# A change to a kernel

A Trainium2 kernel in raw Bass. Each change is traced through the code before it is run; then its result is given, and at the end why.

## The inputs

From the reference program:

~~~python
D_MODEL = 1024
BATCH = 1
SEQ = 256
DEPTH = 1
D_FF = 2816
PLE_DIM = 256
HG_HEADS = 4
HG_KDIM = 128
HG_VDIM = 128
HG_FDIM = HG_HEADS * HG_KDIM
HG_WIDTH = HG_HEADS * HG_VDIM
CHUNK = 64
MLA_HEADS = 4
Q_LORA = 256
KV_LORA = 128
NOPE_DIM = 128
ROPE_DIM = 64
V_DIM = 128
QK_DIM = NOPE_DIM + ROPE_DIM
MLA_WIDTH = MLA_HEADS * V_DIM
QBLOCK = 128
ROPE_THETA = 10000.0
MIX_WIDTH = HG_WIDTH + MLA_WIDTH
IN_SIZES = (HG_FDIM, HG_FDIM, HG_WIDTH, HG_WIDTH, Q_LORA, KV_LORA, ROPE_DIM)
IN_WIDTH = sum(IN_SIZES)
EPS = 1e-6
POOL_GROUPS = 4
POOL_WINDOWS = (2, 4, 8, 16)
POOL_GROUP_W = 128
POOL_W = POOL_GROUPS * POOL_GROUP_W
POOL_OUT_GROUP_W = D_MODEL // POOL_GROUPS
ATTN_HEADS = 16
HEAD_DIM = 64
ATTN_W = ATTN_HEADS * HEAD_DIM
Q_BLOCK = 128
N_BRANCH = 2
IN_W = POOL_W + 3 * ATTN_W + ATTN_HEADS + N_BRANCH * D_MODEL
PEER_HEADS = 8
N_KEYS = 128
N_EXPERTS = N_KEYS * N_KEYS
PEER_HALF = 128
PEER_KEY_DIM = 2 * PEER_HALF
PEER_TOPK = 16
TOK_CHUNK = 128
N_MOD = 6
def setup_inputs(seed=0):
    out = dict(first_inputs(seed))
    for name, value in second_inputs(seed + 1).items():
        if name != "x":
            out[name + "_2"] = value
    return out
def setup_inputs(seed=0):
    import zlib
    import numpy as np
    out = dict(_drawn_inputs(seed))
    spreads = {}
    factors = {'ln_ffn1': 4.16,
     'ln_mix': 2.889,
     'hg_out_norm': 4.942,
     'q_a_norm': 8.0,
     'kv_a_norm': 7.815,
     'ln_ffn2': 5.098,
     'ln_ple': 64.0,
     'norm1_g_2': 4.739,
     'pool_scale_2': 6.008,
     'norm2_g_2': 31.832,
     'final_g_2': 7.905}
    for name, (base, spread) in spreads.items():
        noise = np.random.default_rng([zlib.crc32(name.encode()), seed]).standard_normal(out[name].shape)
        drawn = base * np.exp(spread * noise) if base else spread * noise
        out[name] = __import__('jax').numpy.asarray(drawn.astype(out[name].dtype))
    for name, factor in factors.items():
        out[name] = (out[name] * factor).astype(out[name].dtype)
    return out
~~~

## The kernel

This version passes the check below. Parts that the changes do not touch are left out, as marked.

~~~python
from contextlib import ExitStack
import numpy as np
import concourse.bass as bass
from concourse import mybir
P = 128
T = 256
TB = T // P
D = 1024
C = D // P
FF = 2816
FC = FF // P
FB = FF // T
HH = 4
ROPE = 64
QK = 128 + ROPE
# ... lines 16 to 25 left out
BANKS = 4
# ... lines 27 to 81 left out
    at, out = 0, {}
# ... lines 83 to 93 left out
class Chain:
    def __init__(self, eng, sem, apart):
        self.eng, self.sem, self.waited, self.n, self.turn = eng, sem, apart, 0, 0
    def __call__(self, ins, apart=False):
        self.n += 1
        ins.then_inc(self.sem, 1)
# ... lines 100 to 109 left out
def program(nc, a, out):
    with ExitStack() as ctx:
        sems = {}
        def S(name):
            if name not in sems:
                sems[name] = ctx.enter_context(nc.semaphore(name))
            return sems[name]
        def sb(name, shape, dt=F32):
            return ctx.enter_context(nc.sbuf_tensor(name, shape, dt))
        ps = ctx.enter_context(nc.psum_tensor("ps", [P, 8, 512], F32))
        ring = sb("ring", [P, RAW, SLOT])
        vec = sb("vec", [P, N_VEC])
        con = sb("con", [P, N_CON])
        small = sb("small", [P, N_SMALL])
        keys = sb("keys", [P, 2 * PH, P])
        wf = sb("wf", [P, C, 96])
        lev_mask = sb("lev_mask", [P, LEVELS + 1, P], I32)
        inv_count = sb("inv_count", [P, 4, T])
        h = sb("h", [P, C, T])
        sq = sb("sq", [P, C, T])
        ones = sb("ones", [P, P])
        zeros = sb("zeros", [P, P])
# ... lines 132 to 138 stand in the diff
        lb = sb("lb", [P, 8, HH])
        cos = sb("cos", [ROPE, T])
        sin = sb("sin", [ROPE, T])
        with nc.sbuf_tensor("rows_w", [P, 4, 2 * D], F32) as rows_w:
            pass
        whi = sb("whi", [P, TILES, TILE], F32R)
        wlo = sb("wlo", [P, TILES, TILE], F32R)
        with nc.sbuf_tensor("rows_x", [P, 2, 2 * D], F32) as rows_x:
            pass
        nh = sb("nh", [P, C, T], F32R)
        nl = sb("nl", [P, C, T], F32R)
        with nc.sbuf_tensor("arena", [P, ARENA], F32) as arena:
            pass
        gh = sb("gh", [P, FC, T], F32R)
        gl = sb("gl", [P, FC, T], F32R)
# ... lines 154 to 162 left out
        def V(name, j=0, n=1):
            lo = VEC[name][0] + j
            return vec[:, lo:lo + n]
# ... lines 166 to 168 left out
        ident = K("ident")
# ... lines 170 to 187 left out
        hg, ho = heads(m["g"], HH), heads(m["o"], HH)
        csq, osq, ostd = sq[:, 0:3, :], sq[:, 0:HH, :], sq[:, HH:C, :]
        cq, cqn = heads(m["cq"], 3), heads(m["cqn"], 3)
# ... lines 191 to 199 left out
        ga, gb, o2 = heads(s["ga"], C), heads(s["gb"], C), sq
        at = 0
# ... lines 202 to 318 left out
        def _(pe):
            mm = nc.tensor.matmul
            def bank(n, turn=0):
                if n >= BANKS:
                    pe.wait_ge(S("banks_freed"), turn + (n - BANKS + 1))
# ... lines 324 to 328 left out
            def features(n, turn=0, split_at=None, between=None):
                r = bank(n, turn)
                for t in range(2):
# ... lines 332 to 344 left out
                    if between and t == 0:
                        between()
            def tokens(n):
                r = bank(n)
# ... lines 349 to 353 left out
                for b in range(TB):
                    for k in range(C):
                        cols = slice(b * P, (b + 1) * P)
# ... lines 357 to 361 left out
            def modulation(n, turn=0):
                pe.wait_ge(S("mod_summed"), turn + (n + MOD_RING))
                for j in range(2 * MOD_RING):
                    to = ps[:, 7, 2 * n + j:2 * n + j + 1] if isinstance(turn, int) else \
                        ps[:, 7, bass.ds(turn * 2 + (2 * n + j), 1)]
                    last = mm(to, mod_sum[:, j // 2, (j % 2) * P:(j % 2 + 1) * P], ones[:, 0:1], start=True, stop=True)
                last.then_inc(S("mod_read"), 1)
# ... lines 369 to 381 stand in the diff
                for j in range(1, 4):
                    features(n + j)
                with pe.Fori(1, turns) as i:
                    for j in range(4):
                        features(n + j, i * 4)
                        if j == 1:
                            modulation(mod - MOD_RING, i * 2)
# ... lines 389 to 391 left out
                for j in range(C):
                    r = bank(first + j)
# ... lines 394 to 407 left out
                    if j == 0:
                        modulation(mod + (turns - 1) * MOD_RING)
                    if j == 6:
                        modulation(mod + turns * MOD_RING)
                    if j >= 2:
# ... lines 413 to 424 stand in the diff
                    if extra:
                        extra(j)
# ... lines 427 to 431 left out
                square_sum(m, C - 2)
                square_sum(m, C - 1)
# ... lines 434 to 446 stand in the diff
            def values(n, value, probs):
                pe.wait_ge(S("probs_ready"), n + 1)
                for hd in range(4):
                    nc.tensor.transpose(ps[:, 5, hd * P:(hd + 1) * P], probs[:, hd * P:(hd + 1) * P], ident)
                for b in range(TB):
                    for hd in range(4):
                        at = 512 + hd * T + b * P
                        last = nc.tensor.transpose(ps[:, 6 + b, hd * P:(hd + 1) * P], probs[:, at:at + P], ident)
# ... lines 455 to 458 left out
                for hd in range(4):
                    last = value(hd)
                last.then_inc(S("attended"), 1)
            pe.wait_ge(S("constants"), 2)
            keep_busy(36, bank=5)
# ... lines 464 to 470 stand in the diff
                if n == 0:
                    pe.wait_ge(S("std_ready"), 2)
                else:
                    pe.wait_ge(S("level_read"), n)
                for hd in range(HH):
                    for b in range(TB):
                        at = slice(b * P, (b + 1) * P)
# ... lines 478 to 480 left out
            def latent(n):
                if 2 <= n <= 10:
                    pe.wait_ge(S("latent_copied"), n - 1)
# ... lines 484 to 498 stand in the diff
                        last = mm(to[0:width, j, :], w_q_up[:, k, hd * QK + off:hd * QK + off + width],
                                  cqn[:, k, :], start=(k == 0), stop=(k == 1))
                last.then_inc(S("latent_ready"), 1)
            def k_up(n):
                to = latent(n)
                if n == 5:
                    pe.wait_ge(S("latent_normed"), 2)
                for j in range(2):
                    last = mm(to[:, j, :], w_kv_up[:, (n - 5) * 2 + j, 0:P], cqn[:, 2, :], start=True, stop=True)
                last.then_inc(S("latent_ready"), 1)
            def v_up(n):
                to = latent(n)
                b = n - 7
                mm(to.rearrange("p t n -> p (t n)"), cqn[:, 2, b * P:(b + 1) * P], w_kv_up[:, :, P:2 * P],
                   start=True, stop=True).then_inc(S("latent_ready"), 1)
            def swapped(n):
                to = latent(n)
                j = (n - 9) * 2
                if n == 9:
                    pe.wait_ge(S("latent_copied"), 9)
                if n == 11:
                    pe.wait_ge(S("rotated"), 1)
                width = min(2, HH + 1 - j) * T
                mm(to.rearrange("p t n -> p (t n)")[0:ROPE, 0:width], K("swap", ROPE),
                   xr[0:ROPE, j:j + width // T, :], start=True, stop=True).then_inc(S("latent_ready"), 1)
# ... lines 524 to 529 left out
            features(S_IN + 5)
            level(1, hqf, hk)
            tokens(S_IN + 6)
# ... lines 533 to 538 stand in the diff
            features(S_IN + 8)
            k_up(5)
# ... lines 541 to 549 left out
            keep_busy(4, bank=3)
            level(6, hqf, hk)
            swapped(11)
            keep_busy(8, bank=3)
            level(7, hqf, hk)
            keep_busy(10, bank=3)
            pe.wait_ge(S("level_operands"), LEVELS + 2)
            pe.wait_ge(S("level_read"), LEVELS + 1)
            for hd in range(HH):
# ... lines 559 to 562 left out
            for hd in range(HH):
                to = ps[:, hd // 2, (hd % 2) * T:(hd % 2 + 1) * T]
                cols = slice(hd * P, (hd + 1) * P)
                mm(to[:, 0:P], hv[:, 0, cols], scT[:, hd, 0, :], start=True, stop=True)
                mm(to[:, P:T], hv[:, 1, cols], scT[:, hd, 1, :], start=True, stop=False)
                last = mm(to[:, P:T], hv[:, 0, cols], sc7[:, hd, :], start=False, stop=True)
# ... lines 569 to 577 stand in the diff
                return mm(to, rot[0:ROPE, hd, at], rot[0:ROPE, HH, 0:upto], start=False, stop=True)
            def mla_value(hd):
                to = ps[:, 5 + hd // 2, (hd % 2) * T:(hd % 2 + 1) * T]
                pt = m["prT"]
                cols = slice(hd * P, (hd + 1) * P)
                mm(to[:, 0:P], va[:, 0, cols], pt[:, cols], start=True, stop=True)
# ... lines 584 to 591 stand in the diff
            pe.wait_ge(S("hg_gated"), 1)
            residual(S_OUT, 2, 2)
# ... lines 594 to 605 left out
            def forget():
                pe.wait_ge(S("shifted"), C)
                pe.wait_ge(S("ple_added"), 4)
                for k in range(C):
                    last = mm(ps[0:96, 5, 0:T], wf[:, k, :], sq[:, k, :], start=(k == 0), stop=(k == C - 1))
                last.then_inc(S("forget_ready"), 1)
            for base, step in ((S_IN2, features), (S_IN2 + 4, features), (S_IN2 + 8, tokens)):
                for j in range(4):
                    if base == S_IN2 and j == 0:
                        step(base, split_at=5)
# ... lines 616 to 621 stand in the diff
                    head = 4 * group + hd
                    return mm(to, qp[:, head, b * P:(b + 1) * P], kp[:, head, 0:(b + 1) * P], start=True, stop=True)
                return score
            def fa_value(group):
                def value(hd):
                    head = 4 * group + hd
                    rows = slice((hd % 2) * AD, (hd % 2 + 1) * AD)
                    to = ps[rows, 4, (hd // 2) * T:(hd // 2 + 1) * T]
                    pt, cols = s["prT"], slice(head * AD, (head + 1) * AD)
# ... lines 631 to 634 left out
                return value
            pe.wait_ge(S("decay_rows"), 4)
            pe.wait_ge(S("banks_freed"), S_IN2 + 12)
            slot = S_IN2 + 12
            rest = attention(1, fa_score(0), fa_value(0), s["pr"])
            for group in range(4):
                for j in range(2):
                    features(slot)
                    slot += 1
                pe.wait_ge(S("attended_read"), group + 1)
                keep_busy(12, bank=4)
                rest()
                if group < 3:
                    rest = attention(group + 2, fa_score(group + 1), fa_value(group + 1), s["pr"])
# ... lines 649 to 701 left out
            for b in range(4):
                mm(ps[:, 4 + b, :], zeros[:, :], zeros[:, :].unsqueeze(1).to_broadcast([P, 4, P]), start=True, stop=False,
                   skip_group_check=True)
# ... lines 705 to 710 left out
            def weigh(g):
# ... lines 712 to 717 left out
                mm(ps[:, acc + 1, :], diagonal(g), rows[:, D + 512:2 * D], start=False, stop=False,
                   skip_group_check=True).then_inc(S("weighed"), 1)
# ... lines 720 to 722 left out
        def _(act):
# ... lines 724 to 729 left out
            def square(m, c):
# ... lines 731 to 736 left out
                if m:
                    act.wait_ge(S("sum_ready"), m)
                scale = coef[:, 3 * C + c:3 * C + c + 1] if m == 4 else 1.0
                fn(sq[:, c, :], h[:, c, :], ACT.Square, scale=scale).then_inc(S("squared"), 1)
            def plain_square(c):
# ... lines 742 to 748 stand in the diff
                    act.wait_ge(S("scaled"), k * C + c + 1)
                    fn(nh[:, c, :], sq[:, c, :], ACT.Identity, bias=mod[:, first + c:first + c + 1]
                       ).then_inc(S("high_x"), 1)
                act.wait_ge(S("low_x"), (6 + 2 * k) * C)
                for c in range(C):
                    fn(sq[:, c, :], sq[:, c, :], ACT.Identity, bias=mod[:, first + c:first + c + 1]
                       ).then_inc(S("shifted"), 1)
            def high(tile, turn=0):
                slot = tile // 2
                if tile % 2 == 0:
                    act.wait_ge(S(f"landed{slot % RAW}"), turn * (16 // RAW) + 16 * (slot // RAW + 1))
# ... lines 760 to 762 left out
                fn(whi[:, tile % TILES, :], ring[:, slot % RAW, at:at + TILE], ACT.Copy).then_inc(S("high_w"), 1)
# ... lines 764 to 770 left out
            def high_x(c, x=sq):
# ... lines 772 to 788 left out
            def sines():
                act.wait_ge(S("angle"), 1)
                own(fn(sin[:, :], ang[:, 0, :], ACT.Sin))
                fn(cos[:, :], ang[:, 0, :], ACT.Sin, scale=0.5).then_inc(S("sines"), 1)
            def gate(n, b, before, turn=0):
# ... lines 794 to 796 left out
                fn(silu[:, :, :], pair(n % BANKS), ACT.Silu).then_inc(S("silu_ready"), 1)
# ... lines 798 to 823 left out
            def copied(slot, *ins):
                ins[-1].then_inc(S("banks_freed"), 1)
            act.wait_ge(S("banks_freed"), S_IN)
            for j in range(2):
                product(S_IN + j)
                fn(heads(m["b1"], HH)[:, 2 * j:2 * j + 2, :], pair((S_IN + j) % BANKS), ACT.Sigmoid)
                copied(S_IN + j, fn(hk[:, 2 * j:2 * j + 2, :], pair((S_IN + j) % BANKS), ACT.Sigmoid, scale=-1.0))
            for j in range(2):
                product(S_IN + 2 + j)
                copied(S_IN + 2 + j, fn(hq[:, 2 * j:2 * j + 2, :], pair((S_IN + 2 + j) % BANKS), ACT.Copy))
            product(S_IN + 4)
            copied(S_IN + 4, fn(cq[:, 0:2, :], pair((S_IN + 4) % BANKS), ACT.Copy))
            act.wait_ge(S("banks_freed"), S_IN + 5)
            fn(csq[:, 0:2, :], cq[:, 0:2, :], ACT.Square).then_inc(S("latent_squared"), 1)
            product(S_IN + 5)
            own(fn(cq[:, 2, :], pair((S_IN + 5) % BANKS)[:, 0, :], ACT.Copy))
            copied(S_IN + 5, fn(xr[0:ROPE, HH, :], pair((S_IN + 5) % BANKS)[0:ROPE, 1, :], ACT.Copy))
            fn(csq[:, 2, :], cq[:, 2, :], ACT.Square).then_inc(S("latent_squared"), 1)
            def values_out(j):
                product(S_IN + 6 + j)
                copied(S_IN + 6 + j, fn(hv[:, :, j * T:(j + 1) * T], pair((S_IN + 6 + j) % BANKS), ACT.Copy))
            def latent_out(n, to, rows=P):
                act.wait_ge(S("latent_ready"), n + 1)
                src = ps[0:rows, 6 + n % 2, :]
                fn(to, src if len(to.shape) == 2 else src.rearrange("p (t n) -> p t n", t=2), ACT.Copy
# ... lines 849 to 856 stand in the diff
            latent_out(3, xr[0:ROPE, 0:2, :], ROPE)
            latent_out(4, xr[0:ROPE, 2:4, :], ROPE)
            def out_gate(j):
                product(S_IN + 8 + j)
                copied(S_IN + 8 + j, fn(hg[:, 2 * j:2 * j + 2, :], pair((S_IN + 8 + j) % BANKS), ACT.Silu))
# ... lines 862 to 867 left out
            act.wait_ge(S("hg_out"), 1)
            fn(osq[:, :, :].rearrange("p h t -> p (h t)"), ps[:, 0:2, :].rearrange("p b n -> p (b n)"), ACT.Square
# ... lines 870 to 877 stand in the diff
            def turned_probs(n, prT):
                act.wait_ge(S("probsT_ready"), n + 1)
# ... lines 880 to 882 left out
            exponentials(0, m["pr"])
            turned_probs(0, m["prT"])
            act.wait_ge(S("hg_gated"), 1)
            for c in range(C):
                if c == HH:
# ... lines 888 to 898 left out
            for j in range(4):
# ... lines 900 to 902 left out
                fn(silu[:, :, :], pair((S_PLE + j) % BANKS), ACT.Sigmoid).then_inc(S("ple_gate"), 1)
# ... lines 904 to 909 left out
            square(4, C - 1)
            plain_square(C - 2)
# ... lines 912 to 918 stand in the diff
            for dst, base in ((qp, S_IN2), (kp, S_IN2 + 4)):
                for j in range(4):
                    product(base + j)
                    src = pair((base + j) % BANKS)
                    fn(dst[0:AD, 4 * j:4 * j + 4:2, :], src[0:AD, :, :], ACT.Copy)
                    copied(base + j, fn(dst[AD:P, 4 * j + 1:4 * j + 4:2, :], src[AD:P, :, :], ACT.Copy))
                    if base == S_IN2 and j == 2:
                        act.wait_ge(S("decay_abs"), 1)
                        own(fn(fl[0:96, 1, :], fl[0:96, 1, :], ACT.Exp))
                        fn(fl[0:96, 1, :], fl[0:96, 1, :], ACT.Ln, bias=1.0).then_inc(S("decay_log"), 1)
            for j in range(4):
                product(S_IN2 + 8 + j)
                copied(S_IN2 + 8 + j, fn(v2[:, :, j * T:(j + 1) * T], pair((S_IN2 + 8 + j) % BANKS), ACT.Copy))
            def in2_out(j):
                slot = S_IN2 + 12 + j
                product(slot)
                if j < 2:
                    copied(slot, fn(up[:, 2 * j:2 * j + 2, 16:16 + T], pair(slot % BANKS), ACT.Copy))
                else:
                    to = ga if j < 6 else gb
                    c = (j - 2) % 4 * 2
                    copied(slot, fn(to[:, c:c + 2, :], pair(slot % BANKS), ACT.Sigmoid))
            for group in range(4):
                exponentials(group + 1, s["pr"])
# ... lines 943 to 985 left out
            def activate(j, q, first, size):
# ... lines 987 to 991 left out
                for k in range(first, first + size):
# ... lines 993 to 995 left out
                    fn(diagonal(g), ident, ACT.Copy, scale=u["w"][:, k:k + 1]).then_inc(S("diagonals"), 1)
            def finish(b):
# ... lines 998 to 1006 left out
                fn(lb[:, 6 + b, 0:1], lb[:, 4 + b, 1:2], ACT.Sqrt, bias=lb[:, 6 + b, 2:3], scale=1.0 / D
# ... lines 1008 to 1018 left out
            act.wait_ge(S("inverted"), 1)
            act.wait_ge(S("gained"), 2)
            fn(out_rows[:, 1, 512:D], e["junk"][:, 512:D], ACT.Copy, scale=lb[:, 7, 1:2]).then_inc(S("second_ready"), 1)
            act.wait_ge(S("second_ready"), 1)
            act.dma_start(out[P:T, 512:D], out_rows[:, 1, 512:D]).then_inc(S("stored"), 16)
        @block.vector
        def _(dve):
            v = nc.vector
            own = Chain(dve, S("dve_own"), S("dve_waited"))
            def cols(ap, n):
                return ap.unsqueeze(2).to_broadcast([ap.shape[0], ap.shape[1], n])
            def over(ap, n):
# ... lines 1031 to 1040 stand in the diff
                scaled(m, gain, to, sem)
            tile = 0
            def product(n, turn=0):
# ... lines 1044 to 1049 left out
            def low_x(at, x=sq):
# ... lines 1051 to 1054 left out
            def low_shifted(at, first):
                for c in range(C):
                    dve.wait_ge(S("high_x"), at * C + c + 1)
                    v.scalar_tensor_tensor(nl[:, c, :], sq[:, c, :], mod[:, first + c:first + c + 1],
# ... lines 1059 to 1065 left out
            def angles(part):
                if part == 0:
                    rows = V("lb", 0, 2 * HH).rearrange("p (r h) -> p r h", r=2)
                    own(v.tensor_tensor(lb[:, 4, :], rows[:, 0, :], rows[:, 1, :], ALU.max))
                    v.tensor_tensor(lb[:, 0:2, :], rows, over(lb[:, 4, :], 2), ALU.subtract).then_inc(S("lb_shifted"), 1)
                    dve.wait_ge(S("pos_landed"), 16)
                    dve.wait_ge(S("con_landed"), 16)
                    own(v.tensor_copy(ang[:, 1, :], posi[:, :]))
                    own(v.tensor_scalar(ang[:, 0, :], ang[:, 1, :], K("inv_freq", ROPE), None, ALU.mult))
                    own(v.tensor_scalar(ang[:, 1, :], ang[:, 0, :], TURN_INV, None, ALU.mult))
                    own(v.tensor_scalar(ang[:, 2, :], ang[:, 1, :], ROUND, None, ALU.add))
                else:
                    own(v.tensor_scalar(ang[:, 1, :], ang[:, 2, :], ROUND, None, ALU.subtract))
                    for part in TURN:
                        own(v.scalar_tensor_tensor(ang[:, 0, :], ang[:, 1, :], -part, ang[:, 0, :], ALU.mult, ALU.add))
                    v.tensor_scalar(ang[:, 0, :], ang[:, 0, :], HALF_TURN, -HALF_TURN, ALU.min, ALU.max
                                    ).then_inc(S("angle"), 1)
# ... lines 1083 to 1112 left out
            def swiglu(n, before, mod):
                nonlocal tile
                turns, pairs = FB // 2, mod // 2
                for b in range(2):
                    gated(n + 2 * b, b, before)
                    weighted(mod + b, pairs)
                tile -= 8
                with dve.Fori(1, turns) as i:
                    own.loop(i - 1, 2 * C)
                    for b in range(2):
                        gated(n + 2 * b, i * 2 + b, before, i * 4)
                        weighted(mod + b, i + pairs, i * 2)
# ... lines 1125 to 1127 left out
            def modulated(first):
                dve.wait_ge(S("mod_read"), (first + MODS // 2) // MOD_RING)
                own(v.tensor_tensor(mod[:, 2 * first:2 * first + MODS], ps[:, 7, 2 * first:2 * first + MODS],
                                    V("b_mod", 2 * first, MODS), ALU.add))
            swiglu(S_FFN1, 0, 0)
            def half_residual(slot, mod):
                turns = FB // 2
                for j in range(C):
                    product(slot + j)
                    v.scalar_tensor_tensor(h[:, j, :], ps[:, (slot + j) % BANKS, 0:T], 0.5, h[:, j, :], ALU.mult,
# ... lines 1138 to 1145 stand in the diff
            own(v.tensor_tensor(coef[:, 2 * C:3 * C], V("final1", 0, C), V("final1", 0, C), ALU.mult))
            dve.sem_inc(S("gain_squared"), 1)
            norm(1, V("mix", 0, C), sq, "normed")
            low_x(1)
            modulated(0)
            f = heads(m["b0"], HH)
            raw = heads(m["b1"], HH)
            for hd in range(HH):
# ... lines 1154 to 1162 left out
            def level_read(n):
                dve.wait_ge(S("level_ready"), n + 1)
                v.copy_predicated(m["sc"].rearrange("p (x t) -> p x t", x=2 * HH),
                                  over(lev_mask[:, n, :], 2 * HH),
                                  ps[:, 4:6, :].rearrange("p b n -> p (b n)").rearrange("p (x t) -> p x t", x=2 * HH)
                                  ).then_inc(S("level_read"), 1)
            def widen(n):
                z = 2 ** n
                src, dst = m[f"b{n % 2}"], m[f"b{(n + 1) % 2}"]
                blocks = HH * T // z
# ... lines 1173 to 1179 left out
            level_read(0)
            level_read(1)
# ... lines 1182 to 1197 stand in the diff
                if n >= 5:
                    j = (n - 5) * 2
                    k = min(2, HH + 1 - j)
                    dve.wait_ge(S("latent_ready"), 10 + n - 5)
# ... lines 1202 to 1209 left out
            def softmax(n, pr, st, scale):
                p0 = pr[:, 0:512].rearrange("p (h t) -> p h t", h=4)
                p1 = pr[:, 512:1536].rearrange("p (h t) -> p h t", h=4)
                dve.wait_ge(S("scores_ready"), n + 1)
                if n >= 2:
                    dve.wait_ge(S("probsT_ready"), n)
                v.scalar_tensor_tensor(p0, ps[:, 5, :].rearrange("p (h t) -> p h t", h=4), scale,
                                       over(causal[:, P:2 * P], 4), ALU.mult, ALU.add)
                own(v.scalar_tensor_tensor(p1, ps[:, 6:8, :].rearrange("p b n -> p (b n)").rearrange(
                    "p (h t) -> p h t", h=4), scale, over(causal, 4), ALU.mult, ALU.add))
                v.tensor_reduce(st[:, 0:4], p0, AX, ALU.max)
                own(v.tensor_reduce(st[:, 4:8], p1, AX, ALU.max))
                v.tensor_tensor(p0, p0, cols(st[:, 0:4], P), ALU.subtract)
                own(v.tensor_tensor(p1, p1, cols(st[:, 4:8], T), ALU.subtract))
                dve.sem_inc(S("logits"), 1)
            def normalise(n, pr, st):
                p0 = pr[:, 0:512].rearrange("p (h t) -> p h t", h=4)
                p1 = pr[:, 512:1536].rearrange("p (h t) -> p h t", h=4)
                dve.wait_ge(S("probs_exp"), n + 1)
                v.tensor_reduce(st[:, 8:12], p0, AX, ALU.add)
                own(v.tensor_reduce(st[:, 12:16], p1, AX, ALU.add))
                own(v.reciprocal(st[:, 16:24], st[:, 8:16]))
# ... lines 1232 to 1247 stand in the diff
            dve.wait_ge(S("banks_freed"), S_OUT)
            low_x(2)
            for j in range(4):
                product(S_OUT + j)
                v.tensor_tensor(h[:, 2 * j:2 * j + 2, :], pair((S_OUT + j) % BANKS), h[:, 2 * j:2 * j + 2, :], ALU.add
                                ).then_inc(S("banks_freed"), 1)
            norm(2, V("ffn2", 0, C), sq, "normed")
# ... lines 1255 to 1257 left out
            norm(3, V("ple", 0, C), sq, "normed")
# ... lines 1259 to 1269 left out
            def modulated_norm(m, gain, scale_at, also=None):
                co = coef[:, 0:C]
                own(v.tensor_scalar(coef[:, C:2 * C], mod[:, scale_at:scale_at + C], 1.0, None, ALU.add))
                own(v.tensor_tensor(co, coef[:, C:2 * C], gain, ALU.mult))
                if also is not None:
                    own(v.tensor_tensor(co, co, also, ALU.mult))
                norm(m, co, sq, "scaled")
# ... lines 1277 to 1285 stand in the diff
            own(v.tensor_scalar(fl[0:96, 2, :], fl[0:96, 0, :], -1.0, None, ALU.mult))
            v.tensor_tensor(fl[0:96, 1, :], fl[0:96, 0, :], fl[0:96, 2, :], ALU.min).then_inc(S("decay_abs"), 1)
# ... lines 1288 to 1293 left out
            unscale = float(AD) ** 0.5
# ... lines 1295 to 1297 left out
            for row, odd in ((AD, 0), (0, 1)):
                rs = slice(row, row + 32)
# ... lines 1300 to 1303 left out
            for group in range(4):
                n = group + 1
                softmax(n, s["pr"], s["st"], float(AD) ** -0.5)
                normalise(n, s["pr"], s["st"])
# ... lines 1308 to 1311 left out
            for c in range(C):
# ... lines 1313 to 1315 left out
                ins = v.scalar_tensor_tensor(ga[:, c, :], ps[:, 5 + g % 2, t * T:(t + 1) * T], V("pool_scale", c),
                                             ga[:, c, :], ALU.mult, ALU.mult)
                if t == 1:
                    ins.then_inc(S("pool_read"), 1)
# ... lines 1320 to 1322 left out
            v.tensor_tensor(gb[:, :, :], gb[:, :, :], ga[:, :, :], ALU.add).then_inc(S("branches"), 1)
            low_x(6, gb)
            for j in range(4):
                product(S_OUT2 + j)
                for t in range(2):
                    c = 2 * j + t
                    ins = v.scalar_tensor_tensor(h[:, c, :], pair((S_OUT2 + j) % BANKS)[:, t, :],
                                                 mod[:, 2 * C + c:2 * C + c + 1], h[:, c, :], ALU.mult, ALU.add)
                ins.then_inc(S("banks_freed"), 1)
            modulated_norm(5, V("norm2", 0, C), 4 * C)
            low_shifted(7, 3 * C)
            v.tensor_tensor(gtb, cols(mod[:, 5 * C:6 * C], P),
                            ones[:, :].unsqueeze(1).to_broadcast([P, C, P]), ALU.mult).then_inc(S("gate_columns"), 1)
# ... lines 1336 to 1415 left out
            def scaled_last():
# ... lines 1417 to 1419 left out
                    dve.sem_inc(S("gained"), 1)
                inverse(1)
                dve.sem_inc(S("inverted"), 1)
# ... lines 1423 to 1443 left out
        def _(pool):
# ... lines 1445 to 1449 left out
            g.memset(ones[:, :], 1.0).then_inc(S("constants"), 2)
# ... lines 1451 to 1523 left out
def constants():
    con = np.zeros((P, N_CON), np.float32)
    def put(name, value, rows=P):
# ... lines 1527 to 1544 left out
    at = np.arange(P)
    masks = np.zeros((P, LEVELS + 1, P), np.int32)
    masks[:, 0] = np.eye(P)
    for n in range(LEVELS):
        sb, tb = at[:, None] >> n, at[None, :] >> n
# ... lines 1550 to 1552 left out
def kernel(**inputs):
# ... lines 1554 to 1568 left out
    latent = np.concatenate([w_in[:, 2048:2496], np.zeros((D, 64), np.float32)], 1)
# ... lines 1570 to 1583 left out
    for at in (0, 16, 64, 80):
# ... lines 1585 to 1605 left out
    for name, value in arrays.items():
        value = np.ascontiguousarray(value)
# ... lines 1608 to 1613 left out
~~~

## The check

Each version is built for the chip and then run in the instruction-level simulator with its race detector on. The run must end, and the outputs must be finite and agree with the reference within bounds. A version can fail by a data race, a semaphore race, a deadlock, NaN or inf, wrong values, a read of memory that it has not written, or a refusal by the build. The simulator fills memory that was never written with NaN and refuses most reads of bytes that still belong to an earlier tile.

## Change 1, to the kernel above

~~~diff
--- before.py
+++ after.py
@@ -132,7 +132,7 @@
         pT = sb("pT", [P, 2, T])
         eps = sb("eps", [P, 2])
         std = sb("std", [P, 2, T])
-        rstd = sb("rstd", [P, 2, T])
+        rinv = sb("rinv", [P, 24])
         mod = sb("mod", [P, 6 * C])
         coef = sb("coef", [P, 4 * C])
         silu = sb("silu", [P, 2, T])
@@ -369,13 +369,27 @@
             def keep_busy(n, bank):
                 for _ in range(n):
                     mm(ps[:, bank, 3 * P:4 * P], ones[:, :], ones[:, :], start=True, stop=True, skip_group_check=True)
+            def sums_of_tokens(bank, x, c):
+                if c == 0:
+                    mm(ps[:, bank, 0:TB], zeros[:, :], ones[:, 0:TB], start=True, stop=False, skip_group_check=True)
+                for b in range(TB):
+                    mm(ps[:, bank, b:b + 1], x[:, c, b * P:(b + 1) * P], ones[:, 0:1], start=False, stop=False,
+                       skip_group_check=True)
             def square_sum(m, c):
                 pe.wait_ge(S("squared"), m * C + c + 1)
                 if c == 0 and m:
                     pe.wait_ge(S("std_ready"), m)
-                last = mm(ps[:, 4, 0:T], ones[:, :], sq[:, c, :], start=(c == 0), stop=(c == C - 1))
+                sums_of_tokens(4, sq, c)
                 if c == C - 1:
-                    last.then_inc(S("sum_ready"), 1)
+                    mm(ps[:, 4, 0:TB], zeros[:, :], ones[:, 0:TB], start=False, stop=True, skip_group_check=True
+                       ).then_inc(S("sum_ready"), 1)
+            def spread(m):
+                pe.wait_ge(S("inverted"), m + 1)
+                keep_busy(2, bank=6)
+                for b in range(TB):
+                    last = mm(ps[:, 4, T + b * P:T + (b + 1) * P], rinv[:, b:b + 1].to_broadcast([P, P]), ident,
+                              start=True, stop=True, skip_group_check=True)
+                last.then_inc(S("spread"), 1)
             def swiglu(n, mod, blocks_before, m, split_at):
                 turns = FB // 2
                 features(n, split_at=split_at)
@@ -413,12 +427,21 @@
                         square_sum(m, j - 2)
                 square_sum(m, C - 2)
                 square_sum(m, C - 1)
-                keep_busy(15, bank=6)
+                keep_busy(6, bank=6)
+                spread(m)
+                keep_busy(9, bank=6)
             def plain_sum(c):
                 pe.wait_ge(S("plain_squared"), c + 1)
-                last = mm(ps[:, 7, 0:T], ones[:, :], ga[:, c, :], start=(c == 0), stop=(c == C - 1))
+                sums_of_tokens(7, ga, c)
                 if c == C - 1:
-                    last.then_inc(S("plain_summed"), 1)
+                    mm(ps[:, 7, 0:TB], zeros[:, :], ones[:, 0:TB], start=False, stop=True, skip_group_check=True
+                       ).then_inc(S("plain_summed"), 1)
+            def plain_spread():
+                pe.wait_ge(S("plain_inverted"), 1)
+                for b in range(TB):
+                    last = mm(ps[:, 7, T + b * P:T + (b + 1) * P], rinv[:, 2 + b:3 + b].to_broadcast([P, P]), ident,
+                              start=True, stop=True, skip_group_check=True)
+                last.then_inc(S("plain_spread"), 1)
             def residual(slot, split_at, m, extra=None, plain=False):
                 for j in range(4):
                     features(slot + j, split_at=None if j else split_at)
@@ -434,13 +457,17 @@
                 if plain:
                     plain_sum(C - 2)
                     plain_sum(C - 1)
-                keep_busy(15, bank=(slot + 2) % BANKS)
-            def attention(n, score, value, out_banks):
+                keep_busy(6, bank=(slot + 2) % BANKS)
+                spread(m)
+                keep_busy(9, bank=(slot + 2) % BANKS)
+            def attention(n, score, value, out_banks, between=None):
                 if n >= 1:
                     pe.wait_ge(S("probsT_copied"), n)
                 for hd in range(4):
                     score(hd, 0, ps[:, 5, hd * P:(hd + 1) * P])
                 for hd in range(4):
+                    if between and hd in between:
+                        between[hd]()
                     last = score(hd, 1, ps[:, 6 + hd // 2, (hd % 2) * T:(hd % 2 + 1) * T])
                 last.then_inc(S("scores_ready"), 1)
                 return lambda: values(n, value, out_banks)
@@ -464,7 +491,9 @@
             for c in range(C):
                 square_sum(0, c)
             pe.wait_ge(S("con_landed"), 16)
-            keep_busy(12, bank=5)
+            keep_busy(4, bank=5)
+            spread(0)
+            keep_busy(9, bank=5)
             swiglu(S_FFN1, 0, 0, 1, 0)
             def level(n, q, k):
                 pe.wait_ge(S("level_operands"), n + 1)
@@ -484,15 +513,24 @@
                 return ps[:, 6 + n % 2, :].rearrange("p (t n) -> p t n", t=2)
             def latent_sums():
                 pe.wait_ge(S("latent_squared"), 2)
-                to = latent(0)
-                mm(to[:, 0, :], ones[:, :], csq[:, 0, :], start=True, stop=False)
-                mm(to[:, 0, :], ones[:, :], csq[:, 1, :], start=False, stop=True)
-                mm(to[:, 1, :], ones[:, :], csq[:, 2, :], start=True, stop=True).then_inc(S("latent_ready"), 1)
+                to = ps[:, 6, :]
+                for b in range(TB):
+                    at = slice(b * P, (b + 1) * P)
+                    mm(to[:, b:b + 1], csq[:, 0, at], ones[:, 0:1], start=True, stop=False)
+                    mm(to[:, b:b + 1], csq[:, 1, at], ones[:, 0:1], start=False, stop=True)
+                    last = mm(to[:, TB + b:TB + b + 1], csq[:, 2, at], ones[:, 0:1], start=True, stop=True)
+                last.then_inc(S("latent_ready"), 1)
+            def latent_spread():
+                pe.wait_ge(S("latent_inverted"), 1)
+                for b in range(2 * TB):
+                    last = mm(ps[:, 6, b * P:(b + 1) * P], rinv[:, 4 + b:5 + b].to_broadcast([P, P]), ident,
+                              start=True, stop=True)
+                last.then_inc(S("latent_spread"), 1)
             def q_up(n):
                 to = latent(n)
                 width, off = (P, 0) if n < 3 else (ROPE, P)
-                if n == 1:
-                    pe.wait_ge(S("latent_normed"), 1)
+                if n <= 2:
+                    pe.wait_ge(S("latent_normed"), n)
                 for j in range(2):
                     hd = (n - 1) % 2 * 2 + j
                     for k in range(2):
@@ -533,6 +571,7 @@
             latent_sums()
             level(2, hqf, hk)
             tokens(S_IN + 7)
+            latent_spread()
             for n in (1, 2, 3, 4):
                 q_up(n)
             level(3, hqf, hk)
@@ -569,9 +608,17 @@
             last.then_inc(S("hg_out"), 1)
             def hg_sums():
                 pe.wait_ge(S("hg_squared"), 1)
-                for j in range(2):
-                    last = mm(ps[:, 2 + j, :], ones[:, :], osq[:, 2 * j:2 * j + 2, :], start=True, stop=True)
+                for hd in range(HH):
+                    for b in range(TB):
+                        at = TB * hd + b
+                        last = mm(ps[:, 2, at:at + 1], osq[:, hd, b * P:(b + 1) * P], ones[:, 0:1], start=True, stop=True)
                 last.then_inc(S("hg_sums"), 1)
+            def hg_spread():
+                pe.wait_ge(S("hg_inverted"), 1)
+                for at in range(HH * TB):
+                    last = mm(ps[:, 2 + at // 4, at % 4 * P:(at % 4 + 1) * P],
+                              rinv[:, 8 + at:9 + at].to_broadcast([P, P]), ident, start=True, stop=True)
+                last.then_inc(S("hg_spread"), 1)
             def mla_score(hd, b, to):
                 at, upto = slice(b * P, (b + 1) * P), (b + 1) * P
                 mm(to, qn[:, hd, at], kn[:, hd, 0:upto], start=True, stop=False)
@@ -584,8 +631,7 @@
                 mm(to[:, P:T], va[:, 0, cols], pt[:, 512 + hd * P:512 + (hd + 1) * P], start=True, stop=False)
                 return mm(to[:, P:T], va[:, 1, cols], pt[:, 1024 + hd * P:1024 + (hd + 1) * P], start=False, stop=True)
             pe.wait_ge(S("rope_done"), 1)
-            rest = attention(0, mla_score, mla_value, m["pr"])
-            hg_sums()
+            rest = attention(0, mla_score, mla_value, m["pr"], between={0: hg_sums, 2: hg_spread})
             keep_busy(44, bank=4)
             rest()
             pe.wait_ge(S("attended_read"), 1)
@@ -616,6 +662,7 @@
                     else:
                         step(base + j)
                     if base == S_IN2 and j == 1:
+                        plain_spread()
                         forget()
             def fa_score(group):
                 def score(hd, b, to):
@@ -742,7 +789,7 @@
                 fn(ga[:, c, :], h[:, c, :], ACT.Square).then_inc(S("plain_squared"), 1)
             def root(m):
                 act.wait_ge(S("sum_ready"), m + 1)
-                fn(std[:, 0, :], ps[:, 4, 0:T], ACT.Sqrt, bias=eps[:, 1:2] if m == 4 else eps[:, 0:1], scale=1.0 / D
+                fn(std[:, 0, 0:TB], ps[:, 4, 0:TB], ACT.Sqrt, bias=eps[:, 1:2] if m == 4 else eps[:, 0:1], scale=1.0 / D
                    ).then_inc(S("std_ready"), 1)
             def shift(k, first):
                 for c in range(C):
@@ -849,8 +896,9 @@
                    ).then_inc(S("latent_copied"), 1)
             values_out(0)
             act.wait_ge(S("latent_ready"), 1)
-            own(fn(std[:, 0, :], ps[:, 6, 0:T], ACT.Sqrt, bias=eps[:, 0:1], scale=1.0 / (2 * P)))
-            fn(std[:, 1, :], ps[:, 6, T:2 * T], ACT.Sqrt, bias=eps[:, 0:1], scale=1.0 / P).then_inc(S("latent_copied"), 1)
+            own(fn(std[:, 0, 0:TB], ps[:, 6, 0:TB], ACT.Sqrt, bias=eps[:, 0:1], scale=1.0 / (2 * P)))
+            fn(std[:, 0, TB:2 * TB], ps[:, 6, TB:2 * TB], ACT.Sqrt, bias=eps[:, 0:1], scale=1.0 / P
+               ).then_inc(S("latent_copied"), 1)
             values_out(1)
             latent_out(1, qn[:, 0:2, :])
             latent_out(2, qn[:, 2:4, :])
@@ -870,8 +918,8 @@
                ).then_inc(S("hg_squared"), 1)
             fn(m["o"], ps[:, 0:2, :].rearrange("p b n -> p (b n)"), ACT.Copy).then_inc(S("hg_copied"), 1)
             act.wait_ge(S("hg_sums"), 1)
-            fn(ostd[:, :, :].rearrange("p h t -> p (h t)"), ps[:, 2:4, :].rearrange("p b n -> p (b n)"), ACT.Sqrt,
-               bias=eps[:, 0:1], scale=1.0 / P).then_inc(S("hg_std"), 1)
+            fn(std[:, 0, 4:4 + HH * TB], ps[:, 2, 0:HH * TB], ACT.Sqrt, bias=eps[:, 0:1], scale=1.0 / P
+               ).then_inc(S("hg_std"), 1)
             def exponentials(n, pr):
                 act.wait_ge(S("logits"), n + 1)
                 fn(pr, pr, ACT.Exp).then_inc(S("probs_exp"), 1)
@@ -912,7 +960,7 @@
             plain_square(C - 1)
             root(4)
             act.wait_ge(S("plain_summed"), 1)
-            fn(std[:, 1, :], ps[:, 7, 0:T], ACT.Sqrt, bias=eps[:, 0:1], scale=1.0 / D).then_inc(S("plain_std"), 1)
+            fn(std[:, 1, 0:TB], ps[:, 7, 0:TB], ACT.Sqrt, bias=eps[:, 0:1], scale=1.0 / D).then_inc(S("plain_std"), 1)
             shift(0, 0)
             act.wait_ge(S("padded"), 1)
             act.wait_ge(S("banks_freed"), S_IN2)
@@ -1031,10 +1079,11 @@
                 return ap.unsqueeze(1).to_broadcast([ap.shape[0], n, ap.shape[1]])
             def inverse_std(m):
                 dve.wait_ge(S("std_ready"), m + 1)
-                own(v.reciprocal(rstd[:, 0, :], std[:, 0, :]))
+                v.reciprocal(rinv[:, 0:TB], std[:, 0, 0:TB]).then_inc(S("inverted"), 1)
             def scaled(m, gain, to, sem):
+                dve.wait_ge(S("spread"), m + 1)
                 for c in range(C):
-                    v.scalar_tensor_tensor(to[:, c, :], h[:, c, :], gain[:, c:c + 1], rstd[:, 0, :], ALU.mult,
+                    v.scalar_tensor_tensor(to[:, c, :], h[:, c, :], gain[:, c:c + 1], ps[:, 4, T:2 * T], ALU.mult,
                                            ALU.mult).then_inc(S(sem), 1)
             def norm(m, gain, to, sem):
                 inverse_std(m)
@@ -1138,8 +1187,8 @@
                                            ALU.add).then_inc(S("banks_freed"), 1)
                     if j < 4:
                         weighted(mod + 2 * turns + j // 2, turns + mod // 2, part=j % 2)
-                    if mod == 0 and j in (3, 4):
-                        angles(j - 3)
+                    if mod == 0 and j in (4, 5):
+                        angles(j - 4)
                     if mod == 0 and j == 6:
                         bounds()
             half_residual(S_DOWN1, 0)
@@ -1182,16 +1231,20 @@
             widen(0)
             def latent_inverse():
                 dve.wait_ge(S("latent_copied"), 1)
-                own(v.reciprocal(rstd[:, :, :].rearrange("p a t -> p (a t)"), std[:, :, :].rearrange("p a t -> p (a t)")))
+                v.reciprocal(rinv[:, 4:4 + 2 * TB], std[:, 0, 0:2 * TB]).then_inc(S("latent_inverted"), 1)
+            def latent_scaled():
+                dve.wait_ge(S("latent_spread"), 1)
                 for k in range(2):
-                    last = v.scalar_tensor_tensor(cqn[:, k, :], cq[:, k, :], V("q_a", k), rstd[:, 0, :], ALU.mult, ALU.mult)
+                    last = v.scalar_tensor_tensor(cqn[:, k, :], cq[:, k, :], V("q_a", k), ps[:, 6, 0:T], ALU.mult, ALU.mult)
                 last.then_inc(S("latent_normed"), 1)
-                v.scalar_tensor_tensor(cqn[:, 2, :], cq[:, 2, :], V("kv_a"), rstd[:, 1, :], ALU.mult, ALU.mult
+                v.scalar_tensor_tensor(cqn[:, 2, :], cq[:, 2, :], V("kv_a"), ps[:, 6, T:2 * T], ALU.mult, ALU.mult
                                        ).then_inc(S("latent_normed"), 1)
             latent_inverse()
             for n in range(2, LEVELS + 1):
                 level_read(n)
                 widen(n - 1)
+                if n == 2:
+                    latent_scaled()
                 if n == 4:
                     dve.wait_ge(S("latent_copied"), 5)
                     v.tensor_tensor(rt[0:ROPE, :, :], xr[0:ROPE, :, :], over(cos[:, :], HH + 1), ALU.mult)
@@ -1232,16 +1285,17 @@
                 v.tensor_tensor(p0, p0, cols(st[:, 16:20], P), ALU.mult)
                 own(v.tensor_tensor(p1, p1, cols(st[:, 20:24], T), ALU.mult))
                 dve.sem_inc(S("probs_ready"), 1)
-            softmax(0, m["pr"], m["st"], float(QK) ** -0.5)
             dve.wait_ge(S("hg_std"), 1)
-            own(v.reciprocal(osq[:, 0:2, :], ostd[:, 0:2, :]))
-            normalise(0, m["pr"], m["st"])
-            own(v.reciprocal(osq[:, 2:HH, :], ostd[:, 2:HH, :]))
+            v.reciprocal(rinv[:, 8:8 + HH * TB], std[:, 0, 4:4 + HH * TB]).then_inc(S("hg_inverted"), 1)
             dve.wait_ge(S("hg_copied"), 1)
+            dve.wait_ge(S("hg_spread"), 1)
             for hd in range(HH):
-                ins = v.scalar_tensor_tensor(ho[:, hd, :], ho[:, hd, :], V("hg_norm", hd), osq[:, hd, :], ALU.mult, ALU.mult)
+                ins = v.scalar_tensor_tensor(ho[:, hd, :], ho[:, hd, :], V("hg_norm", hd),
+                                             ps[:, 2 + hd // 2, hd % 2 * T:(hd % 2 + 1) * T], ALU.mult, ALU.mult)
             own(ins)
             v.tensor_tensor(mixed[:, 0:HH, :], ho[:, :, :], hg[:, :, :], ALU.mult).then_inc(S("hg_gated"), 1)
+            softmax(0, m["pr"], m["st"], float(QK) ** -0.5)
+            normalise(0, m["pr"], m["st"])
             dve.wait_ge(S("attended"), 1)
             v.tensor_copy(mixed[:, HH:C, :].rearrange("p h t -> p (h t)"), ps[:, 5:7, :].rearrange("p b n -> p (b n)")
                           ).then_inc(S("attended_read"), 1)
@@ -1277,9 +1331,10 @@
             modulated_norm(4, V("norm1", 0, C), C, V("final1", 0, C))
             low_shifted(5, 0)
             dve.wait_ge(S("plain_std"), 1)
-            own(v.reciprocal(rstd[:, 1, :], std[:, 1, :]))
+            v.reciprocal(rinv[:, 2:2 + TB], std[:, 1, 0:TB]).then_inc(S("plain_inverted"), 1)
+            dve.wait_ge(S("plain_spread"), 1)
             for c in range(C):
-                ins = v.scalar_tensor_tensor(h[:, c, :], h[:, c, :], V("final1", c), rstd[:, 1, :], ALU.mult, ALU.mult)
+                ins = v.scalar_tensor_tensor(h[:, c, :], h[:, c, :], V("final1", c), ps[:, 7, T:2 * T], ALU.mult, ALU.mult)
             own(ins)
             dve.wait_ge(S("forget_ready"), 1)
             own(v.tensor_scalar(fl[0:96, 0, :], ps[0:96, 5, 0:T], vec[0:96, slice(*VEC["b_f"])], None, ALU.add))
~~~

### Trace

1. The diff in order.
 - Allocation: `rstd [P,2,T]` goes, `rinv [P,24]` comes.
 - PE `sums_of_tokens`, `square_sum`, `spread`: bank 4 columns 0:2 and 256:512, semaphores `squared`, `std_ready`, `sum_ready`, `inverted`, `spread`; dummy matmuls into bank 6.
 - `plain_sum`, `plain_spread`: bank 7, `plain_inverted`, `plain_spread`.
 - `swiglu`, `residual` and the prologue call `spread(m)`; `attention` takes `between`.
 - Latent: bank 6, `latent_inverted`, `latent_spread`; `q_up` waits `latent_normed` for n = 1 and 2.
 - hg: sums in bank 2, spread in banks 2 and 3, `hg_inverted`, `hg_spread`.
 - ACT: square roots into `std[:, 0, 0:2]`, `std[:, 0, 0:4]`, `std[:, 0, 4:12]`, `std[:, 1, 0:2]`.
 - DVE: reciprocals into `rinv` columns 0:2, 2:4, 4:8, 8:16; scaling reads PSUM; hg gating moves before `softmax(0)`; `angles` moves one trip later.

2. Arithmetic of the sums. `mm(ps[:, bank, b:b+1], x[:, c, b*P:(b+1)*P], ones[:, 0:1])` has lhsT = channels × tokens, so the result is one sum per token, on that token's partition. The Trainium skill's PSUM page says a `first_mm` clears the written bits over a whole bank in the quadrants it writes. Could the second column's start erase the first column's sum? The sums use one zero matmul with `start=True` over columns 0:2, then `start=False` throughout, for c = 0, a middle c and c = 7. The last zero matmul adds 0. Interleaved `modulation` goes to bank 7 and features to banks 0 to 3, so bank 4 sees no other start. In `latent_sums`, each two-term column is finished before the next start, which clears bits and not data. Both forms close.

3. The spread. `rinv[:, b:b+1].to_broadcast([P, P])` gives lhsT[k, m] = rinv[k]; with `ident`, out[m, n] = rinv[n]. That is the per-token factor on every partition, columns T+b·128. `ident` lies in `con`; the prologue waits `con_landed` before `spread(0)`. The operands are SBUF and the output is PSUM, which is legal. In `scaled`, `scalar_tensor_tensor` has `h` from SBUF and one tensor from PSUM, within the one-PSUM-input limit. `zeros` is a name the kernel already had; the lines that fill it are left out, so its first write cannot be placed.

4. Counting `spread` against `inverted` for m = 0 to 5. `inverse_std(m)` now ends in `.then_inc(S("inverted"), 1)`, so it stands at m+1 after norm m. `spread(m)` waits m+1 and then raises `spread` to m+1; `scaled` waits m+1. For m = 0: 1, 1, 1. For m = 3: 4, 4, 4. For m = 5: 6, 6, 6. PE does not depend on `scaled` before the spread, so no cycle forms. `rinv[:, 0:2]` is rewritten by norm m+1 only after DVE passed the `spread` wait of norm m.

5. Bank 4 reuse. Does a later PE write reach bank 4 while DVE still reads 256:512? `square_sum(m+1)` waits `squared`, which needs `h` changed by DVE after `scaled`; DVE is strict FIFO by the same page. Level 0 waits `level_operands`, and `features(S_IN)` before it needs the DVE's later `low_x(1)`. This closes, though partly on left-out lines.

6. Latent. PE: `latent_sums`, `level(2)`, `tokens(S_IN + 7)`, `latent_spread`, q_up 1 to 4. DVE: `latent_inverse`, `level_read(2)`, `widen(1)`, `latent_scaled`. `level_read(2)` needs `level(2)`, which PE issues before the spread; `latent_inverse` needs only ACT after `latent_sums`. No cycle is visible. `q_up(2)` writes bank 6, and `latent_normed` at 2 covers both DVE reads of it; `q_up(1)` writes bank 7.

7. hg. `hg_sums` sits before score 0 of block 1 and `hg_spread` before score 2. DVE waits `hg_std`, raises `hg_inverted`, waits `hg_copied` and `hg_spread`, and only afterwards enters `softmax(0)`, which needs `scores_ready`. PE can reach `scores_ready` without the softmax. Sums fill bank 2 columns 0:8, ACT writes `std[:, 0, 4:12]`, and the spread fills banks 2 and 3 after ACT's read. `residual(S_OUT…)` waits `hg_gated`, so banks 2 and 3 are free by then. Plain: `plain_spread` waits only a reciprocal that follows `low_shifted(5, 0)`; DVE's bank 7 read precedes `decay_rows`. Both close.

8. Is each new semaphore name new? `S(name)` returns the existing semaphore if the name is known: `if name not in sems`. `spread`, `plain_inverted`, `plain_spread`, `latent_inverted`, `latent_spread`, `hg_inverted` and `hg_spread` have no other printed use. `inverted` has one. ACT at the end of the kernel:
 `act.wait_ge(S("inverted"), 1)`, then `act.wait_ge(S("gained"), 2)`, then `fn(out_rows[:, 1, 512:D], e["junk"][:, 512:D], ACT.Copy, scale=lb[:, 7, 1:2])`.
DVE in `scaled_last`: `dve.sem_inc(S("gained"), 1)` (indented deeper), then `inverse(1)`, then `dve.sem_inc(S("inverted"), 1)`.
Before the change that was the only printed increment, so the wait at 1 meant `inverse(1)` was done. Now norm 0 brings the same semaphore to 1 at the kernel's start, and it stands at 6 before `scaled_last`. The wait passes at once; 7 would be the value after `inverse(1)`.

9. Does another wait cover the read? `finish(1)` on ACT writes the root into `lb[:, 7, 0:1]` (from `lb[:, 6 + b, 0:1]`), and the scale read is the neighbouring `lb[:, 7, 1:2]`, matching what `inverse(1)` would leave. Its body is left out, but the removed ordering is exactly the one the wait named. The `gained` increments come before `inverse(1)` in DVE's order, so `gained` at 2 does not cover a later instruction. `second_ready` follows the read. No printed wait on ACT lies between `inverse(1)` and the copy. ACT can therefore read `lb[:, 7, 1:2]` while or before DVE writes it.

10. Is this a semaphore race rather than a data race? All printed increments of `inverted` come from DVE, which waits for `spread` after each norm's increment, so a wait at 1 is met by a fixed first increment. What is lost is the order of the two accesses to `lb`. A detector of unordered accesses has that pair on any schedule; a stale scale would be its consequence in the values.

11. Weighing. The sums, the spread layout, the PSUM reuse and the reordering of hg close, partly on left-out lines; the write of `zeros` remains unseen. The certain fault is the reuse of the name `inverted`, which turns the final ACT wait into a no-op and leaves the read of `lb[:, 7, 1:2]` unordered with the DVE's `inverse(1)`. The forecast is a data race on `lb` in the last stage.

Verdict before the run: it fails with a data race (chance of passing: 5 in 100).

### Result

The version failed with a data race.

~~~text
RaceCondition: Single-core race (core 0)
WRITE(lb) without proper synchronization with prior op READ(lb) which is Activation instruction #875, but this WRITE is only synchronized with Activation instructions through #874.
Prior Instruction I-9251 : ACT Activation wait:S[gained]>=2 out=[dt.float32@h_set+1536:[[2048, 128], [1, 512]]] in=[dt.float32@arena_set+15872:[[18608, 128], [1, 512]], 0, dt.float32@lb_set+29:[[32, 128], [1, 1]], 0] func=ActivationFunctionType.Copy  update:S[second_ready]++1
Current Instruction I-12437 : DVE Reciprocal wait:S[last_std]>=2 out=[dt.float32@lb_set+29:[[32, 128], [1, 1]]] in=[dt.float32@lb_set+28:[[32, 128], [1, 1]]]  update:S[dve_own]++1
~~~

## Trying a fix

Steps 8 and 9 found it: ACT's I-9251, Activation #875, reads `lb_set+29` (7·4+1, `lb[:, 7, 1:2]`), which the DVE's I-12437 writes; synchronization reaches only #874. The norms need a semaphore name apart from the final `inverted`; renaming their two uses leaves the tail untouched.

~~~diff
--- before.py
+++ after.py
@@ -385,5 +385,5 @@
                        ).then_inc(S("sum_ready"), 1)
             def spread(m):
-                pe.wait_ge(S("inverted"), m + 1)
+                pe.wait_ge(S("norm_inverted"), m + 1)
                 keep_busy(2, bank=6)
                 for b in range(TB):
@@ -1080,5 +1080,5 @@
             def inverse_std(m):
                 dve.wait_ge(S("std_ready"), m + 1)
-                v.reciprocal(rinv[:, 0:TB], std[:, 0, 0:TB]).then_inc(S("inverted"), 1)
+                v.reciprocal(rinv[:, 0:TB], std[:, 0, 0:TB]).then_inc(S("norm_inverted"), 1)
             def scaled(m, gain, to, sem):
                 dve.wait_ge(S("spread"), m + 1)
~~~

`norm_inverted` runs from 1 to 6 for m = 0 to 5, matching `spread(m)`. The final ACT wait at 1 is again met only after `inverse(1)`, so the read of `lb` follows its write. The patch takes one more semaphore, and left-out lines could already use that name, which is unlikely. A later fault or wrong values hidden behind this race remain possible, but the reported pair lies in the last stage, so passing is likely. Chance of passing: 90 in 100.

The patched version passed the check.

The run confirms that the norms' count alone left the last wait open: with two lines renamed the check passes, though the patched version was not run on a chip. The patch cures the fault, adds no order beyond what change 1 intended, and gives up one further semaphore name. Its two hunks form one rename and were not tested apart. That no left-out line uses `norm_inverted` was a stated guess. That `dve.sem_inc(S("inverted"), 1)` takes effect only after the write of `inverse(1)` is complete rests on left-out lines, the bodies of `inverse` and of `Chain`; the passing run bears it out in the simulator.

## Why change 1 failed

The rule comes from the code: `S(name)` returns the existing semaphore when the name is known, so all users of a name share one count. Before the change, the tail's own increment was the only printed one, and a wait at 1 was enough.

A chip could be harmed too: the Trainium skill's architecture page says engines synchronize only through semaphores, so ACT could scale columns 512:D by a stale value.

The trace in hindsight. Step 8 decided it, by finding that the name was already in use and recounting it. Step 9 found the right pair, and the message confirms both the bytes and the engines. Step 10's forecast of a data race, not a semaphore race, held as well.

Step 9 rested partly on left-out lines: the bodies of `inverse` and `finish`, and the block around `gained`. The message settles that the wait on `gained` did not order the pair. Step 6 speaks of both DVE reads of bank 6; three instructions read it, and `latent_normed` at 2 covers all three. Step 3's doubt about the first write of `zeros`, and step 7's reliance on the left-out `decay_rows` increment, are settled in the simulator by the patched version, which keeps those lines.

To carry over. When a change adds a semaphore in a kernel that looks semaphores up by name, search the whole kernel for that name: an added increment can let an older absolute wait, here `inverted` at 1, pass before the event it stood for.
